# Transformer layer with parallel attention and mLSTM branches

A Trainium2 kernel in Tile, and a series of changes to it. Each change is traced through the code, then its result is given.

The outer loop takes 24 column chunks of `w_in`, two values of `slot` per chunk (`slot` = 2n + m), and `pe` multiplies each chunk with the transposed input, both split into high and low parts. `load` streams weights on the `sync` queue into the `raw` ring, and `split_hi` on `act` and `split_lo` on `dve` turn each raw tile into the two operands. `evacuate` takes a finished PSUM bank and spawns generators (`conv`, `gates`, `mlstm_head`, `gate_a`, `attend`, `gate_z`) that `run_side` advances by at most one step per value of `slot`. A last loop of eight passes multiplies the gated results by `w_out`, normalizes the rows and adds the input. Data dependences and the buffer slots of shared tags order the engines, and the kernel is built under `tc.manual_schedule()`, so the traces take each engine's work in code order.

## The inputs

The reference program's inputs, by name, type and shape:

~~~text
x: float32 [1, 256, 1024]
rel_bias: float32 [32, 8]
g_pre: float32 [1, 1024]
g_post: float32 [1, 1024]
w_in: float32 [1, 1024, 6144]
conv_w: float32 [1, 4, 1024]
conv_b: float32 [1, 1024]
wq_m: float32 [1, 256, 4, 4]
wk_m: float32 [1, 256, 4, 4]
wv_m: float32 [1, 256, 4, 4]
w_if: float32 [1, 3072, 8]
b_if: float32 [1, 8]
mh_norm: float32 [1, 1024]
skip: float32 [1, 1024]
w_out: float32 [1, 2048, 1024]
~~~

## The kernel

This version passes the check below.

~~~python
import math
from contextlib import ExitStack
import numpy as np
import concourse.bass as bass
import concourse.tile as tile
from concourse import mybir
from concourse._compat import with_exitstack
F32 = mybir.dt.float32
F32R = mybir.dt.float32r
AF = mybir.ActivationFunctionType
OP = mybir.AluOpType
PSUM = bass.MemoryType.PSUM
DRAM = bass.MemoryType.DRAM
P = 128
D = 1024
S = 256
KT = D // P
AH = 8
MH = 4
EH = 256
ROW = 6 * D
NEG = -1.0e30
REL_BUCKETS = 32
REL_MAX_DIST = 2048
RMS_EPS = 1e-6
LN_EPS = 1e-5
WAKE = 5
WAKE2 = 3
VWAIT = 1
CONV = (1, 3, 4, 5)
GATES = 9
HEADS = 17
HSTEP = 2
ASTEP = 2
def dram(ap, offset, dims):
    return bass.AP(tensor=ap.tensor, offset=ap.offset + offset, ap=[list(d) for d in dims])
@with_exitstack
def hybrid_layer(ctx, tc, x, rel_bias, g_pre, g_post, w_in, conv_w, conv_b, wq_m, wk_m, wv_m,
                 w_if, b_if, mh_norm, skip, w_out, onehot, out):
    nc = tc.nc
    pe, act, dve, pool = nc.tensor, nc.scalar, nc.vector, nc.gpsimd
    cst = ctx.enter_context(tc.tile_pool(name="cst", bufs=1))
    wts = ctx.enter_context(tc.tile_pool(name="wts", bufs=3))
    wrk = ctx.enter_context(tc.tile_pool(name="wrk", bufs=2))
    psm = ctx.enter_context(tc.tile_pool(name="psm", bufs=8, space=PSUM))
    drm = ctx.enter_context(tc.tile_pool(name="drm", bufs=1, space=DRAM))
    ctx.enter_context(tc.manual_schedule())
    def bank(name):
        return psm.tile([P, 512], F32, tag="bank", name=name)
    def raw_tile(name):
        return wts.tile([P, 2048], F32, tag="raw", name=name)
    def half_kb(name, n):
        return wrk.tile([P, n], F32, tag="kb2", name=name, bufs=6)
    chunks = [("m", c, 4 * D + 256 * c) for c in range(4)]
    chunks += [("g", c, 3 * D + 256 * c) for c in range(4)]
    for pr in range(4):
        if pr == 3:
            chunks += [("z", c, 5 * D + 256 * c) for c in range(4)]
        chunks += [(kind, pr, base + 256 * pr) for kind, base in (("q", 0), ("k", D), ("v", 2 * D))]
    NIN = len(chunks)
    NALL = NIN + 8
    raws, his, los = {}, {}, {}
    def load(n, parts=1):
        if n >= NALL:
            return
        r = raws[n] = raw_tile("raw%d" % n)
        if n < NIN:
            r = r.rearrange("p (k c) -> p k c", c=256)
            w = KT // parts
            for i in range(parts):
                nc.sync.dma_start(r[:, i * w:(i + 1) * w, :],
                                  dram(w_in, i * w * P * ROW + chunks[n][2],
                                       [[ROW, P], [P * ROW, w], [1, 256]]))
        else:
            nc.sync.dma_start(r.rearrange("p (k c) -> p k c", c=D),
                              dram(w_out, order[n - NIN] * P * D, [[D, P], [P * D, 2], [1, D]]))
    def split_hi(n, i, parts=2):
        if n >= NALL:
            return
        if i == 0:
            his[n] = wts.tile([P, 2048], F32R, tag="hi", name="hi%d" % n)
        w = 2048 // parts
        sl = slice(i * w, (i + 1) * w)
        act.copy(his[n][:, sl], raws[n][:, sl])
    def split_lo(n, i, parts=2):
        if n >= NALL or n < 0:
            return
        if i == 0:
            los[n] = wts.tile([P, 2048], F32R, tag="lo", name="lo%d" % n)
        w = 2048 // parts
        sl = slice(i * w, (i + 1) * w)
        dve.tensor_tensor(los[n][:, sl], raws[n][:, sl], his[n][:, sl].bitcast(F32), OP.subtract)
    order = [8, 10, 12, 14, 0, 2, 4, 6]
    big = ctx.enter_context(tc.tile_pool(name="big", bufs=1))
    vecs = cst.tile([64, P], F32, name="vecs")
    xin = big.tile([P, 2, D], F32, tag="qp", name="xin")
    nc.scalar.dma_start(vecs[0:8, :], dram(g_pre, 0, [[P, 8], [1, P]]))
    def load_x(c):
        for t in range(2):
            nc.sync.dma_start(xin[:, t, c * 512:(c + 1) * 512],
                              dram(x, t * P * D + c * 512, [[D, P], [1, 512]]))
    load_x(0)
    load_x(1)
    load(0, parts=4)
    load(1, parts=2)
    ones = cst.tile([P, 256], F32, name="ones")
    dve.memset(ones, 1.0)
    ident = cst.tile([P, P], F32, name="ident")
    pool.affine_select(ident, ones[:, 0:P], pattern=[[1, P]], compare_op=OP.is_equal, fill=0.0,
                       base=0, channel_multiplier=-1)
    nhalf = cst.tile([P, 2], F32, name="nhalf")
    pool.memset(nhalf, -0.5)
    wake = wrk.tile([P, 2], F32, name="wake")
    act.activation(wake, ones[:, 0:2], AF.Silu)
    def stay_awake(n):
        wk = bank("wake")
        for _ in range(n):
            pe.matmul(wk[:, 0:P], ones[:, 0:P], ones[:, 0:P], start=True, stop=True)
    stay_awake(WAKE)
    cols = cst.tile([P, 64], F32, name="cols")
    hhi = cst.tile([P, KT, S], F32R, name="hhi")
    hlo = cst.tile([P, KT, S], F32R, name="hlo")
    xc = big.tile([P, KT, S], F32, tag="xc", name="xc")
    hp = {}
    def turn(k0):
        for k in range(k0, k0 + 4):
            hp[k] = bank("hp")
        for t in range(2):
            if k0 == 0 and t == 1:
                vp = bank("vp")
                pe.transpose(vp[:, 0:8], vecs[0:8, :], ident[0:8, 0:8])
                dve.tensor_copy(cols[:, 0:8], vp[:, 0:8])
            for k in range(k0, k0 + 4):
                pe.transpose(hp[k][:, t * P:(t + 1) * P], xin[:, t, k * P:(k + 1) * P], ident)
        for k in range(k0, k0 + 4):
            act.activation(hhi[:, k, :], hp[k][:, 0:S], AF.Copy, scale=cols[:, k:k + 1])
            dve.scalar_tensor_tensor(hlo[:, k, :], hp[k][:, 0:S], cols[:, k:k + 1],
                                     hhi[:, k, :].bitcast(F32), op0=OP.mult, op1=OP.subtract)
            if k % 2 == 1:
                split_hi(0, k // 2, parts=4)
                split_lo(0, k // 2, parts=4)
    rcol = cst.tile([P, 2], F32, name="rcol")
    rbc = cst.tile([P, S], F32, name="rbc")
    def rms_sums():
        junk = xc.rearrange("p a b -> p (a b)")
        ss = wrk.tile([P, 2], F32, name="ss")
        for t in range(2):
            act.activation(junk[:, t * D:(t + 1) * D], xin[:, t, :], AF.Square,
                           accum_out=ss[:, t:t + 1])
        return ss
    def rms_root(ss):
        dve.tensor_scalar(ss, ss, 1.0 / D, RMS_EPS, op0=OP.mult, op1=OP.add)
        pool.tensor_tensor(rcol, ss, nhalf, OP.pow)
    def rms_diag():
        dg = half_kb("dg", S)
        for t in range(2):
            dve.tensor_scalar(dg[:, t * P:(t + 1) * P], ident, rcol[:, t:t + 1], None, op0=OP.mult)
        return dg
    def rms_spread(dg):
        rp = bank("rp")
        pe.matmul(rp[:, 0:S], ones[:, 0:P], dg, start=True, stop=True)
        dve.tensor_copy(rbc, rp[:, 0:S])
    wgt = cst.tile([P, 16, 32], F32, name="wgt")
    sel = cst.tile([P, 8], F32, name="sel")
    bif = cst.tile([MH, 2], F32, name="bif")
    bd = big.tile([P, 16, P], F32R, tag="ym0", name="bd").bitcast(F32)
    bda, bdv = bd[:, 0:8, :], bd[:, 8:16, :]
    bias = cst.tile([P, AH, S], F32, name="bias")
    xm = big.tile([P, KT, S + 3], F32, tag="xm", name="xm")
    v1 = big.tile([P, 2, MH, EH + 1], F32, tag="v1", name="v1")
    tmp = big.tile([P, KT, S], F32, tag="ym1", name="tmp").rearrange("p a b -> p (a b)")
    wb = cst.tile([P, 3, 8, 4], F32, name="wb")
    wk32 = tmp[0:32, 0:128].rearrange("p (t n) -> p t n", n=16)
    wif32 = tmp[0:32, 128:896].rearrange("p (t n) -> p t n", n=32)
    relm = cst.tile([REL_BUCKETS + 1, AH], F32, name="relm")
    oneh = tmp[0:REL_BUCKETS + 1, 896:1280]
    blk = cst.tile([P, 32], F32, name="blk")
    blt = cst.tile([32, P], F32, name="blt")
    def setup_early():
        pool.affine_select(blk, ones[:, 0:32], pattern=[[-4, 32]], compare_op=OP.is_ge, fill=0.0,
                           base=0, channel_multiplier=1)
        pool.affine_select(blk, blk, pattern=[[4, 32]], compare_op=OP.is_ge, fill=0.0,
                           base=3, channel_multiplier=-1)
        pool.affine_select(blt, ones[0:32, 0:P], pattern=[[1, P]], compare_op=OP.is_ge, fill=0.0,
                           base=0, channel_multiplier=-4)
        pool.affine_select(blt, blt, pattern=[[-1, P]], compare_op=OP.is_ge, fill=0.0,
                           base=3, channel_multiplier=4)
        pool.memset(xm[:, :, 0:3], 0.0)
        pool.memset(v1[:, :, :, EH:EH + 1], 1.0)
        pool.memset(relm[REL_BUCKETS:REL_BUCKETS + 1, :], NEG)
    for o, v, n in ((8, conv_w, 32), (40, conv_b, 8), (48, mh_norm, 8), (56, skip, 8)):
        nc.sync.dma_start(vecs[o:o + n, :], dram(v, 0, [[P, n], [1, P]]))
    for i, w in enumerate((wq_m, wk_m, wv_m)):
        nc.sync.dma_start(wb[:, i], dram(w, 0, [[4, P], [512, 8], [1, 4]]))
    nc.sync.dma_start(wk32, dram(wk_m, 0, [[16, 32], [512, 8], [1, 16]]))
    load(2)
    nc.sync.dma_start(wif32, dram(w_if, 0, [[32, 32], [1024, 24], [1, 32]]))
    nc.sync.dma_start(bif, dram(b_if, 0, [[1, MH], [MH, 2]]))
    nc.sync.dma_start(relm[0:REL_BUCKETS, :], rel_bias)
    nc.sync.dma_start(oneh, onehot)
    def setup():
        pool.memset(wgt, 0.0)
        yield 1
        vp2 = bank("vp2")
        pe.transpose(vp2[:, 0:64], vecs, ident[0:64, 0:64])
        dve.tensor_copy(cols[:, 8:64], vp2[:, 8:64])
        dve.tensor_reduce(sel, ident.rearrange("p (j g) -> p g j", g=32)[:, 0:8, :],
                          axis=mybir.AxisListType.X, op=OP.add)
        yield 1
        kr = bank("kr")
        pe.matmul(kr[:, 0:128], blt, wk32.rearrange("p t n -> p (t n)"), start=True, stop=True)
        qk = half_kb("qk", 128).rearrange("p (t j o) -> p t j o", j=4, o=4)
        dve.tensor_tensor(qk, wb[:, 0].unsqueeze(2).to_broadcast([P, 8, 4, 4]),
                          kr[:, 0:128].rearrange("p (t j o) -> p t j o", j=4, o=4), OP.mult)
        aqk = cst.tile([P, 8, 4], F32, name="aqk")
        dve.tensor_reduce(aqk, qk, axis=mybir.AxisListType.X, op=OP.add)
        dve.tensor_scalar(aqk, aqk, EH ** -0.5, None, op0=OP.mult)
        for t in range(8):
            for dst, src in ((bda, aqk), (bdv, wb[:, 2])):
                pool.tensor_tensor(dst[:, t, :].rearrange("p (m j) -> p m j", j=4),
                                   src[:, t, :].unsqueeze(1).to_broadcast([P, 32, 4]),
                                   blk.unsqueeze(2).to_broadcast([P, 32, 4]), OP.mult)
        yield 1
        weff = tmp[:, 1664:1856].rearrange("p (i t g) -> p i t g", i=3, g=8)
        for i in range(3):
            wr = bank("wr")
            pe.matmul(wr[:, 0:256], blt, wif32[:, 8 * i:8 * i + 8, :].rearrange("p t n -> p (t n)"),
                      start=True, stop=True)
            wf = half_kb("wf", 256).rearrange("p (t g o) -> p t g o", g=8, o=4)
            dve.tensor_tensor(wf, wb[:, i].unsqueeze(2).to_broadcast([P, 8, 8, 4]),
                              wr[:, 0:256].rearrange("p (t o g) -> p t g o", g=8, o=4), OP.mult)
            dve.tensor_reduce(weff[:, i], wf, axis=mybir.AxisListType.X, op=OP.add)
            if i < 2:
                yield 1
        dve.tensor_tensor(wgt[:, 0:8, 0:8], weff[:, 0], weff[:, 1], OP.add)
        dve.tensor_copy(wgt[:, 8:16, 0:8], weff[:, 2])
        yield 1
        bp = bank("bp")
        pe.matmul(bp[0:AH, 0:384], relm, oneh, start=True, stop=True)
        brow = tmp[0:AH, 1280:1664]
        dve.tensor_copy(brow, bp[0:AH, 0:384])
        bdr = drm.tile([AH, 384], F32, name="bdr")
        nc.gpsimd.dma_start(bdr, brow)
        btp = drm.tile([AH, P, S], F32, name="btp")
        nc.gpsimd.dma_start(btp, dram(bdr, P - 1, [[384, AH], [-1, P], [1, S]]))
        nc.gpsimd.dma_start(bias, btp.rearrange("h p k -> p h k"))
    side = []
    def spawn(gen, at):
        side.append([at, gen])
    def run_side(slot):
        for item in list(side):
            if item[0] <= slot:
                wait = next(item[1], None)
                if wait is None:
                    side.remove(item)
                else:
                    item[0] = slot + wait
    ymh = yml = None
    dl = cst.tile([P, MH, 384], F32, name="dl")
    gc = cst.tile([P, 4, MH], F32, name="gc")
    qp = u = None
    def conv(c, ps):
        dve.tensor_tensor(xm[:, 2 * c:2 * c + 2, 3:], ps, rb2, OP.mult)
        yield CONV[c]
        cv = half_kb("cv", 512).rearrange("p (i n) -> p i n", n=S)
        for i in range(2):
            f = 2 * c + i
            act.activation(cv[:, i], xm[:, f, 0:S], AF.Copy, scale=cols[:, 8 + f:9 + f])
        yield 1
        for i in range(2):
            f = 2 * c + i
            for j in range(1, 4):
                dve.scalar_tensor_tensor(cv[:, i], xm[:, f, j:j + S],
                                         cols[:, 8 + 8 * j + f:9 + 8 * j + f], cv[:, i],
                                         op0=OP.mult, op1=OP.add)
            yield 1
            act.activation(xc[:, f, :], cv[:, i], AF.Silu, bias=cols[:, 40 + f:41 + f])
        yield VWAIT
        vps = bank("vps").rearrange("p (t n) -> p t n", n=EH)
        for t in range(2):
            for i in range(2):
                f = 2 * c + i
                pe.matmul(vps[:, t, i * P:(i + 1) * P], xm[:, f, 3 + t * P:3 + (t + 1) * P],
                          bdv[:, f, :], start=True, stop=True)
        dve.tensor_copy(v1[:, :, c, 0:EH], vps)
        yield 1
        qps = bank("qps").rearrange("p (a n) -> p a n", n=S)
        for i in range(2):
            pe.matmul(qps[:, i, :], bda[:, 2 * c + i, :], xc[:, 2 * c + i, :], start=True, stop=True)
        act.copy(qp[:, 2 * c:2 * c + 2, :], qps)
    def row(name):
        return cst.tile([MH, S], F32, name=name)
    def gates():
        gp = bank("gp")
        for n in range(16):
            g = n % 4
            rhs = xc[:, n, :] if n < 8 else xm[:, n - 8, 3:]
            pe.matmul(gp[32 * g:32 * g + 32, 0:S], wgt[:, n, :], rhs, start=n < 4, stop=n >= 12,
                      tile_position=(0, 32 * g))
        gsb = half_kb("gsb", S)
        act.copy(gsb, gp[:, 0:S])
        yield 1
        gif = bank("gif").rearrange("p (a n) -> p a n", n=S)
        for a in range(2):
            pe.matmul(gif[0:MH, a, :], sel[:, 4 * a:4 * a + 4], gsb, start=True, stop=True)
        fb, lf, fc, ar, nm = [row(n) for n in ("fb", "lf", "fc", "ar", "nm")]
        mx, gd = lf, fb
        dve.tensor_scalar(fb, gif[0:MH, 1, :], bif[:, 1:2], None, op0=OP.add)
        dve.scalar_tensor_tensor(lf, fb, -1.0, fb, op0=OP.mult, op1=OP.min)
        yield 1
        act.activation(lf, lf, AF.Exp)
        act.activation(lf, lf, AF.Ln, bias=1.0)
        yield 1
        dve.scalar_tensor_tensor(lf, fb, 0.0, lf, op0=OP.min, op1=OP.subtract)
        dve.tensor_tensor_scan(fc, ones[0:MH, :], lf, 0.0, OP.mult, OP.add)
        dve.scalar_tensor_tensor(ar, gif[0:MH, 0, :], bif[:, 0:1], fc, op0=OP.add, op1=OP.subtract)
        dve.tensor_tensor_scan(mx, ones[0:MH, :], ar, 0.0, OP.mult, OP.max)
        dve.tensor_scalar(nm, mx, -1.0, None, op0=OP.mult)
        dve.tensor_tensor(fb, fc, mx, OP.add)
        yield 1
        act.activation(gd, fb, AF.Exp, scale=-1.0)
        mdr = drm.tile([MH, S], F32, name="mdr")
        nc.gpsimd.dma_start(mdr, nm)
        nc.gpsimd.dma_start(dl[:, :, 0:S], dram(mdr, 0, [[0, P], [S, MH], [1, S]]))
        nc.gpsimd.dma_start(dl[:, :, S:], dram(mdr, P, [[0, P], [S, MH], [1, P]]))
        for o in (0, S):
            pool.affine_select(dl[:, :, o:o + P], dl[:, :, o:o + P], pattern=[[0, MH], [1, P]],
                               compare_op=OP.is_ge, fill=NEG, base=0, channel_multiplier=-1)
        yield 1
        cp = bank("cp")
        for i, (src, t) in enumerate(((ar, 0), (ar, 1), (gd, 0), (gd, 1))):
            pe.transpose(cp[:, 4 * i:4 * i + 4], src[:, t * P:(t + 1) * P], ident[0:MH, 0:MH])
        dve.tensor_copy(gc, cp[:, 0:16].rearrange("p (a h) -> p a h", h=MH))
    def mlstm_head(h):
        act.activation(dl[:, h, 0:S], dl[:, h, 0:S], AF.Exp, bias=gc[:, 0, h:h + 1])
        act.activation(dl[:, h, S:], dl[:, h, S:], AF.Exp, bias=gc[:, 1, h:h + 1])
        yield 1
        sp = bank("sp")
        for i in range(2):
            f = 2 * h + i
            pe.matmul(sp[:, 0:S], xc[:, f, 0:P], qp[:, f, :], start=i == 0, stop=i == 1)
        for i in range(2):
            f = 2 * h + i
            pe.matmul(sp[:, S:384], xc[:, f, P:], qp[:, f, P:], start=i == 0, stop=i == 1)
        g = half_kb("gmat", 384)
        dve.tensor_tensor(g, sp[:, 0:384], dl[:, h, :], OP.mult)
        yield 1
        st = wrk.tile([P, 2, 6], F32, name="st")
        mv = wrk.tile([P, 2, 2], F32, name="mv")
        den = wrk.tile([P, 2], F32, name="den")
        nps = []
        for t in range(2):
            n = bank("nps")
            pe.matmul(n[:, 0:EH + 1], g[:, t * P:(t + 1) * P], v1[:, 0, h, :], start=True, stop=t == 0)
            if t:
                pe.matmul(n[:, 0:EH + 1], g[:, S:], v1[:, 1, h, :], start=False, stop=True)
            nps.append(n)
        for t in range(2):
            dve.bn_stats(st[:, t, :], nps[t][:, 0:EH])
            dve.tensor_copy(den[:, t:t + 1], nps[t][:, EH:EH + 1])
            dve.bn_aggr(mv[:, t, :], st[:, t, :])
        al = wrk.tile([P, 2], F32, name="al")
        dve.scalar_tensor_tensor(al, den, -1.0, gc[:, 2:4, h], op0=OP.mult, op1=OP.max)
        dve.tensor_tensor(al, al, den, OP.max)
        dve.scalar_tensor_tensor(al, al, LN_EPS, al, op0=OP.mult, op1=OP.mult)
        dve.tensor_tensor(al, al, mv[:, :, 1], OP.add)
        pool.tensor_tensor(al, al, nhalf, OP.pow)
        be = wrk.tile([P, 2], F32, name="be")
        dve.scalar_tensor_tensor(be, mv[:, :, 0], -1.0, al, op0=OP.mult, op1=OP.mult)
        yield 1
        hn = wrk.tile([P, 2, EH], F32, name="hn")
        for t in range(2):
            act.activation(hn[:, t, :], nps[t][:, 0:EH], AF.Identity, bias=be[:, t:t + 1],
                           scale=al[:, t:t + 1])
        for e in range(2):
            f = 2 * h + e
            pool.tensor_scalar(u[:, f, :], xc[:, f, :], cols[:, 56 + f:57 + f], None, op0=OP.mult)
        yield 1
        ht = bank("ht").rearrange("p (e n) -> p e n", n=S)
        for e in range(2):
            for t in range(2):
                pe.transpose(ht[:, e, t * P:(t + 1) * P], hn[:, t, e * P:(e + 1) * P], ident)
        for e in range(2):
            f = 2 * h + e
            dve.scalar_tensor_tensor(u[:, f, :], ht[:, e, :], cols[:, 48 + f:49 + f], u[:, f, :],
                                     op0=OP.mult, op1=OP.add)
    gs, yah = {}, {}
    yal = cst.tile([P, 8, S], F32R, name="yal")
    ym = {}
    gq = {}
    rb2 = rbc.unsqueeze(1).to_broadcast([P, 2, S])
    def attend(h):
        qt, kt, vn = [gq[h // 2][:, i] for i in range(3)]
        i = h % 2
        sp = bank("as")
        pe.matmul(sp[:, 0:S], qt[:, i, P:], kt[:, i, :], start=True, stop=True)
        pe.matmul(sp[:, S:384], qt[:, i, 0:P], kt[:, i, 0:P], start=True, stop=True)
        e = half_kb("ae", 384)
        mn = wrk.tile([P, 2], F32, name="amn")
        rs = wrk.tile([P, 2], F32, name="ars")
        parts = ((0, 0, S), (1, S, 384))
        for a, o, z in parts:
            dve.tensor_tensor_reduce(e[:, o:z], sp[:, o:z], bias[:, h, S - (z - o):], -1.0, 3.0e38,
                                     OP.add, OP.min, mn[:, a:a + 1])
        yield 1
        for a, o, z in parts:
            act.activation(e[:, o:z], e[:, o:z], AF.Exp, scale=-1.0, bias=mn[:, a:a + 1],
                           accum_out=rs[:, a:a + 1])
        yield 1
        dve.reciprocal(rs, rs)
        for a, o, z in parts:
            dve.tensor_scalar(e[:, o:z], e[:, o:z], rs[:, a:a + 1], None, op0=OP.mult)
        yield 1
        tp = bank("atp")
        for n, o in enumerate((S, 0, P)):
            pe.transpose(tp[:, n * P:(n + 1) * P], e[:, o:o + P], ident)
        pt = half_kb("apt", 384)
        act.copy(pt, tp[:, 0:384])
        yield 1
        op = bank("ao")
        pe.matmul(op[:, 0:S], vn[:, 0, i * P:(i + 1) * P], pt[:, 0:S], start=True, stop=False)
        pe.matmul(op[:, P:S], vn[:, 1, i * P:(i + 1) * P], pt[:, S:], start=False, stop=True)
        y = half_kb("ay", S)
        dve.tensor_tensor(y, op[:, 0:S], gs[h], OP.mult)
        yield 1
        yah[h] = big.tile([P, S], F32R, tag="ya%d" % h, name="yah")
        act.copy(yah[h], y)
        yield 1
        dve.tensor_tensor(yal[:, h, :], y, yah[h].bitcast(F32), OP.subtract)
    def gate_a(c, ps):
        g = half_kb("g", 512).rearrange("p (a n) -> p a n", n=S)
        dve.tensor_tensor(g, ps, rb2, OP.mult)
        yield 1
        for i in range(2):
            h = 2 * c + i
            gs[h] = big.tile([P, S], F32, tag="ya%d" % h, name="gs")
            act.activation(gs[h], g[:, i], AF.Silu)
    def gate_z(c, ps):
        if c == 0:
            ym["h"] = big.tile([P, 8, S], F32R, tag="v1", name="ymh")
            ym["l"] = big.tile([P, 8, S], F32R, tag="ym0", name="yml")
        z = half_kb("zs", 512).rearrange("p (a n) -> p a n", n=S)
        dve.tensor_tensor(z, ps, rb2, OP.mult)
        yield 1
        act.activation(z, z, AF.Silu)
        f = slice(2 * c, 2 * c + 2)
        yield 1
        dve.tensor_tensor(z, z, u[:, f, :], OP.mult)
        yield 1
        act.copy(ym["h"][:, f, :], z)
        yield 1
        dve.tensor_tensor(ym["l"][:, f, :], z, ym["h"][:, f, :].bitcast(F32), OP.subtract)
    def evacuate(n, ps, slot):
        kind, c, _ = chunks[n]
        if kind == "m":
            spawn(conv(c, ps), slot)
            if c == 3:
                spawn(gates(), slot + GATES)
                for h in range(MH):
                    spawn(mlstm_head(h), slot + HEADS + HSTEP * h)
        elif kind == "z":
            spawn(gate_z(c, ps), slot)
        else:
            if kind == "g":
                spawn(gate_a(c, ps), slot)
            elif kind == "q":
                gq[c] = big.tile([P, 3, 2, S], F32, tag=("ym1", "xm", "ym1", "xm")[c], name="qkv")
                dve.scalar_tensor_tensor(gq[c][:, 0], ps, P ** -0.5, rb2, op0=OP.mult, op1=OP.mult)
            elif kind == "k":
                dve.tensor_tensor(gq[c][:, 1], ps, rb2, OP.mult)
            else:
                for t in range(2):
                    act.activation(gq[c][:, 2, t], ps[:, t], AF.Copy, scale=rcol[:, t:t + 1])
                spawn(attend(2 * c), slot + 1)
                spawn(attend(2 * c + 1), slot + ASTEP)
    def project(ps, n, m, ks, first, last):
        hi = his[n].rearrange("p (k c) -> p k c", c=256)
        lo = los[n].rearrange("p (k c) -> p k c", c=256)
        pairs = ((hi, hhi), (hi, hlo), (lo, hhi))
        for j in ks:
            wt, ht = pairs[j]
            for k in range(KT):
                a, b = wt[:, k, m * P:(m + 1) * P], ht[:, k, :]
                if chunks[n][0] == "v":
                    a, b = ht[:, k, m * P:(m + 1) * P], wt[:, k, :]
                pe.matmul(ps[:, m, :], a, b, start=first and j == ks[0] and k == 0,
                          stop=last and j == ks[-1] and k == KT - 1, skip_group_check=n == 0)
    def project_first(ps, k0):
        hi = his[0].rearrange("p (k c) -> p k c", c=256)
        lo = los[0].rearrange("p (k c) -> p k c", c=256)
        for j, (wt, ht) in enumerate(((hi, hhi), (hi, hlo), (lo, hhi))):
            for k in range(k0, k0 + 2):
                for i in range(2):
                    pe.matmul(ps[:, i, :], wt[:, k, i * P:(i + 1) * P], ht[:, k, :],
                              start=k == 0 and i == 0 and j == 0,
                              stop=k == 7 and i == 1 and j == 2, skip_group_check=True)
    def split_next(n, m):
        split_hi(n + 2, m)
        if m == 0:
            if n > 0:
                split_lo(n + 1, 1)
        else:
            split_lo(n + 2, 0)
        if m == 0 and n == 0:
            load(3)
        elif m == 0:
            load(n + 3)
    turn(0)
    stay_awake(WAKE2)
    turn(4)
    setup_early()
    slot = 0
    done = []
    for n in range(NIN):
        ps = bank("proj").rearrange("p (m n) -> p m n", n=S)
        for m in range(2):
            if n == 2 and m == 0:
                rms_spread(dg)
                qp = u = big.tile([P, KT, S], F32, tag="qp", name="qp")
            while done and n > 1:
                evacuate(*done.pop(0), slot)
            run_side(slot)
            if n == 0:
                if m == 0:
                    project_first(ps, 0)
                    project_first(ps, 2)
                    split_hi(1, 0)
                    split_hi(1, 1)
                    ss0 = rms_sums()
                    split_lo(1, 0)
                    split_lo(1, 1)
                    rms_root(ss0)
                    dg = rms_diag()
                    spawn(setup(), 1)
                else:
                    project_first(ps, 4)
                    project_first(ps, 6)
            else:
                project(ps, n, m, (0, 1, 2), True, True)
            split_next(n, m)
            slot += 1
        done.append((n, ps))
    pieces = ((0, 0, 512), (0, 512, 512), (1, 0, 512), (1, 512, 256), (1, 768, 256))
    acc = []
    def multiply_out(j, p):
        n = NIN + j
        t, c, w = pieces[p]
        for i in range(2):
            f = (order[j] + i) % 8
            yh, yl = (yah[f], yal[:, f]) if order[j] < 8 else (ym["h"][:, f], ym["l"][:, f])
            for q, (yt, wt) in enumerate(((yh, his[n]), (yl, his[n]), (yh, los[n]))):
                pe.matmul(acc[p][:, 0:w], yt[:, t * P:(t + 1) * P], wt[:, i * D + c:i * D + c + w],
                          start=j == 0 and i == 0 and q == 0, stop=j == 7 and i == 1 and q == 2)
    steps = [(((j,), (0, 1)), ((j,), (2, 3, 4))) for j in range(6)]
    steps += [(((6,), (0, 1)), ((7,), (0, 1))), (((6, 7), (2,)), ((6, 7), (3, 4)))]
    xr = go = None
    def finish(p, first, last):
        t, c, w = pieces[p]
        a = acc[p][:, 0:w]
        sq = half_kb("sq", 512)
        act.activation(sq[:, 0:w], a, AF.Square, accum_out=ss[t][:, p:p + 1])
        if first:
            dve.tensor_scalar(ms[t], ss[t][:, p:p + 1], 1.0 / D, RMS_EPS, op0=OP.mult, op1=OP.add)
        else:
            dve.tensor_scalar(ms[t], ss[t][:, p:p + 1], 1.0 / D, ms[t], op0=OP.mult, op1=OP.add)
        dve.tensor_tensor(ob[:, t, c:c + w], a, go[:, c:c + w], OP.mult)
        if last:
            pool.tensor_tensor(ms[t], ms[t], nhalf[:, 0:1], OP.pow)
    def store(t, c, w, queue):
        o = ob[:, t, c:c + w]
        dve.scalar_tensor_tensor(o, o, ms[t], xr[:, t, c:c + w], op0=OP.mult, op1=OP.add)
        queue.dma_start(dram(out, t * P * D + c, [[D, P], [1, w]]), o)
    ss = [wrk.tile([P, 8], F32, name="oss") for _ in range(2)]
    ms = [wrk.tile([P, 1], F32, name="oms") for _ in range(2)]
    for j in range(8):
        for m in range(2):
            while done:
                evacuate(*done.pop(0), slot)
            run_side(slot)
            if not acc:
                acc = [bank("acc%d" % p) for p in range(5)]
            js, ps = steps[j][m]
            for p in ps:
                for jj in js:
                    multiply_out(jj, p)
                if j == 7 and m == 0:
                    finish(0, True, False)
                    finish(1, False, True)
                    store(0, 0, 512, nc.sync)
                    store(0, 512, 512, nc.sync)
                elif j == 7:
                    finish(p - 1, p == 3, False)
            split_next(NIN + j, m)
            slot += 1
        if j == 3:
            xr = big.tile([P, 2, D], F32, tag="xc", name="xr")
            nc.sync.dma_start(xr, dram(x, 0, [[D, P], [P * D, 2], [1, D]]))
            go = big.tile([P, D], F32, tag="ym1", name="go")
            nc.sync.dma_start(go[:, 0:D], dram(g_post, 0, [[0, P], [1, D]]))
            ob = big.tile([P, 2, D], F32, tag="qp", name="ob")
    assert not side
    finish(4, False, True)
    store(1, 0, 384, nc.sync)
    store(1, 384, 384, nc.scalar)
    store(1, 768, 256, nc.sync)
_INS = ["x", "rel_bias", "g_pre", "g_post", "w_in", "conv_w", "conv_b", "wq_m", "wk_m", "wv_m",
        "w_if", "b_if", "mh_norm", "skip", "w_out"]
_OUT = ((1, S, D), "float32")
def _distance_onehot():
    hot = np.zeros((REL_BUCKETS + 1, 384), np.float32)
    half = REL_BUCKETS // 2
    for j in range(384):
        n = 255 - j
        if n < 0:
            b = REL_BUCKETS
        elif n < half:
            b = n
        else:
            b = half + int(math.log(n / half) / math.log(REL_MAX_DIST / half) * (REL_BUCKETS - half))
            b = min(b, REL_BUCKETS - 1)
        hot[b, j] = 1.0
    return hot
def kernel(**inputs):
    import concourse.bacc as _bacc
    import concourse.tile as _tile
    from concourse.bass_utils import run_bass_kernel_spmd as _run
    nc = _bacc.Bacc("TRN2", target_bir_lowering=False, num_devices=1)
    arrays, args = {}, []
    for name in _INS:
        a = np.ascontiguousarray(inputs[name])
        arrays["in_%s_dram" % name] = a
        args.append(nc.dram_tensor("in_%s_dram" % name, a.shape, mybir.dt.from_np(a.dtype),
                                   kind="ExternalInput").ap())
    hot = _distance_onehot()
    arrays["in_onehot_dram"] = hot
    args.append(nc.dram_tensor("in_onehot_dram", hot.shape, F32, kind="ExternalInput").ap())
    args.append(nc.dram_tensor("out_0_dram", _OUT[0], F32, kind="ExternalOutput").ap())
    with _tile.TileContext(nc) as tc:
        hybrid_layer(tc, *args)
    r = _run(nc, [arrays], core_ids=[0])
    return r.results[0]["out_0_dram"]
~~~

## The check

Each version is built for the chip and then run in the instruction-level simulator with its race detector on. The run must end, and the outputs must be finite and agree with the reference within bounds. A version can fail by a data race (a PSUM bank conflict among them), a semaphore race, a deadlock, NaN or inf, wrong values, a read of memory that it has not written, or a refusal by the build. The simulator fills memory that was never written with NaN and refuses most reads of bytes that still belong to an earlier tile. Tile gives a tile its slot at its first write; tiles of one tag take their slots in the order in which the code first writes them, while other ready work may be reordered; a deadlock over slots is found when the kernel is built.

## Change 1, to the kernel above

~~~diff
--- before.py
+++ after.py
@@ -126,12 +126,12 @@
         for k in range(k0, k0 + 4):
             hp[k] = bank("hp")
         for t in range(2):
-            if k0 == 0 and t == 1:
-                vp = bank("vp")
-                pe.transpose(vp[:, 0:8], vecs[0:8, :], ident[0:8, 0:8])
-                dve.tensor_copy(cols[:, 0:8], vp[:, 0:8])
             for k in range(k0, k0 + 4):
                 pe.transpose(hp[k][:, t * P:(t + 1) * P], xin[:, t, k * P:(k + 1) * P], ident)
+        if k0 == 0:
+            vp = bank("vp")
+            pe.transpose(vp[:, 0:8], vecs[0:8, :], ident[0:8, 0:8])
+            dve.tensor_copy(cols[:, 0:8], vp[:, 0:8])
         for k in range(k0, k0 + 4):
             act.activation(hhi[:, k, :], hp[k][:, 0:S], AF.Copy, scale=cols[:, k:k + 1])
             dve.scalar_tensor_tensor(hlo[:, k, :], hp[k][:, 0:S], cols[:, k:k + 1],
@@ -144,9 +144,9 @@
     def rms_sums():
         junk = xc.rearrange("p a b -> p (a b)")
         ss = wrk.tile([P, 2], F32, name="ss")
-        for t in range(2):
-            act.activation(junk[:, t * D:(t + 1) * D], xin[:, t, :], AF.Square,
-                           accum_out=ss[:, t:t + 1])
+        act.activation(junk[:, 0:D], xin[:, 0, :], AF.Square, accum_out=ss[:, 0:1])
+        dve.scalar_tensor_tensor(junk[:, D:], xin[:, 1, :], 1.0, xin[:, 1, :], op0=OP.mult,
+                                 op1=OP.mult, accum_out=ss[:, 1:2])
         return ss
     def rms_root(ss):
         dve.tensor_scalar(ss, ss, 1.0 / D, RMS_EPS, op0=OP.mult, op1=OP.add)
@@ -167,6 +167,7 @@
     bda, bdv = bd[:, 0:8, :], bd[:, 8:16, :]
     bias = cst.tile([P, AH, S], F32, name="bias")
     xm = big.tile([P, KT, S + 3], F32, tag="xm", name="xm")
+    qp = big.tile([P, KT, S], F32, name="qp")
     v1 = big.tile([P, 2, MH, EH + 1], F32, tag="v1", name="v1")
     tmp = big.tile([P, KT, S], F32, tag="ym1", name="tmp").rearrange("p a b -> p (a b)")
     wb = cst.tile([P, 3, 8, 4], F32, name="wb")
~~~

The `vecs` transpose moves after both `xin` transpose passes, the second half's sum of squares in `rms_sums` moves from `act` to `dve`, and an extra `qp` tile is declared in `big`. Two things are to be checked: whether the extra `qp` tile leaves the slot of tag `qp` free for `xin` and the later `qp`, and whether `accum_out` fills `ss[:, 1:2]` before `rms_root` reads it.

The added line `qp = big.tile([P, KT, S], F32, name="qp")` gives no tag, so it falls under its own name, `qp`. At 8 × 256 × 4 bytes it is 8 KiB per partition, the size of `xin`, so the tag does not grow. No instruction writes this tile: `qp = u = None` rebinds the name before any generator runs, and at n = 2 the name gets the tile that is used. A buffer slot is taken at a first write, so only `xin`, the later `qp` and `ob` use it. `xin` is last read by `rms_sums` at `slot` 0, and `conv(0)` first writes `qp` at `slot` 10.

In `rms_sums`, `act` sums 1024 squares into `ss[:, 0:1]`. The `dve` instruction forms `xin` × 1.0 × `xin` over the other 1024 columns and sends its sum to `ss[:, 1:2]`. `rms_root` begins with `dve.tensor_scalar(ss, ss, 1.0 / D, RMS_EPS, ...)`, issued after both. It reads both columns and so depends on both writers.

The moved `vecs` transpose still fills `cols[:, 0:8]` ahead of the `hhi` loop that reads it.

Verdict: it passes the check.

Result: the version passed the check.

## Change 2, to the kernel above

~~~diff
--- before.py
+++ after.py
@@ -48,7 +48,7 @@
     def bank(name):
         return psm.tile([P, 512], F32, tag="bank", name=name)
     def raw_tile(name):
-        return wts.tile([P, 2048], F32, tag="raw", name=name)
+        return wts.tile([P, 2048], F32, tag="raw", name=name, bufs=4)
     def half_kb(name, n):
         return wrk.tile([P, n], F32, tag="kb2", name=name, bufs=6)
     chunks = [("m", c, 4 * D + 256 * c) for c in range(4)]
@@ -93,7 +93,7 @@
     order = [8, 10, 12, 14, 0, 2, 4, 6]
     big = ctx.enter_context(tc.tile_pool(name="big", bufs=1))
     vecs = cst.tile([64, P], F32, name="vecs")
-    xin = big.tile([P, 2, D], F32, tag="qp", name="xin")
+    xin = raw_tile("xin").rearrange("p (t d) -> p t d", d=D)
     nc.scalar.dma_start(vecs[0:8, :], dram(g_pre, 0, [[P, 8], [1, P]]))
     def load_x(c):
         for t in range(2):
@@ -120,7 +120,7 @@
     cols = cst.tile([P, 64], F32, name="cols")
     hhi = cst.tile([P, KT, S], F32R, name="hhi")
     hlo = cst.tile([P, KT, S], F32R, name="hlo")
-    xc = big.tile([P, KT, S], F32, tag="xc", name="xc")
+    xc = big.tile([P, KT, S], F32, name="xc")
     hp = {}
     def turn(k0):
         for k in range(k0, k0 + 4):
@@ -167,6 +167,7 @@
     bda, bdv = bd[:, 0:8, :], bd[:, 8:16, :]
     bias = cst.tile([P, AH, S], F32, name="bias")
     xm = big.tile([P, KT, S + 3], F32, tag="xm", name="xm")
+    qp = big.tile([P, KT, S], F32, name="qp")
     v1 = big.tile([P, 2, MH, EH + 1], F32, tag="v1", name="v1")
     tmp = big.tile([P, KT, S], F32, tag="ym1", name="tmp").rearrange("p a b -> p (a b)")
     wb = cst.tile([P, 3, 8, 4], F32, name="wb")
@@ -258,7 +259,7 @@
     ymh = yml = None
     dl = cst.tile([P, MH, 384], F32, name="dl")
     gc = cst.tile([P, 4, MH], F32, name="gc")
-    qp = u = None
+    u = qp
     def conv(c, ps):
         dve.tensor_tensor(xm[:, 2 * c:2 * c + 2, 3:], ps, rb2, OP.mult)
         yield CONV[c]
@@ -303,8 +304,7 @@
         gif = bank("gif").rearrange("p (a n) -> p a n", n=S)
         for a in range(2):
             pe.matmul(gif[0:MH, a, :], sel[:, 4 * a:4 * a + 4], gsb, start=True, stop=True)
-        fb, lf, fc, ar, nm = [row(n) for n in ("fb", "lf", "fc", "ar", "nm")]
-        mx, gd = lf, fb
+        fb, lf, fc, ar, mx, nm, gd = [row(n) for n in ("fb", "lf", "fc", "ar", "mx", "nm", "gd")]
         dve.tensor_scalar(fb, gif[0:MH, 1, :], bif[:, 1:2], None, op0=OP.add)
         dve.scalar_tensor_tensor(lf, fb, -1.0, fb, op0=OP.mult, op1=OP.min)
         yield 1
@@ -501,24 +501,22 @@
                 split_lo(n + 1, 1)
         else:
             split_lo(n + 2, 0)
-        if m == 0 and n == 0:
-            load(3)
-        elif m == 0:
+        if m == 0 and n > 0:
             load(n + 3)
     turn(0)
     stay_awake(WAKE2)
     turn(4)
     setup_early()
     slot = 0
-    done = []
+    done = None
     for n in range(NIN):
         ps = bank("proj").rearrange("p (m n) -> p m n", n=S)
         for m in range(2):
-            if n == 2 and m == 0:
+            if n == 1 and m == 1:
                 rms_spread(dg)
-                qp = u = big.tile([P, KT, S], F32, tag="qp", name="qp")
-            while done and n > 1:
-                evacuate(*done.pop(0), slot)
+            if done is not None and (n, m) != (1, 0):
+                evacuate(*done, slot)
+                done = None
             run_side(slot)
             if n == 0:
                 if m == 0:
@@ -532,6 +530,7 @@
                     rms_root(ss0)
                     dg = rms_diag()
                     spawn(setup(), 1)
+                    load(3)
                 else:
                     project_first(ps, 4)
                     project_first(ps, 6)
@@ -539,7 +538,7 @@
                 project(ps, n, m, (0, 1, 2), True, True)
             split_next(n, m)
             slot += 1
-        done.append((n, ps))
+        done = (n, ps)
     pieces = ((0, 0, 512), (0, 512, 512), (1, 0, 512), (1, 512, 256), (1, 768, 256))
     acc = []
     def multiply_out(j, p):
@@ -574,8 +573,9 @@
     ms = [wrk.tile([P, 1], F32, name="oms") for _ in range(2)]
     for j in range(8):
         for m in range(2):
-            while done:
-                evacuate(*done.pop(0), slot)
+            if done is not None:
+                evacuate(*done, slot)
+                done = None
             run_side(slot)
             if not acc:
                 acc = [bank("acc%d" % p) for p in range(5)]
@@ -593,11 +593,11 @@
             split_next(NIN + j, m)
             slot += 1
         if j == 3:
-            xr = big.tile([P, 2, D], F32, tag="xc", name="xr")
+            xr = raw_tile("xr").rearrange("p (t d) -> p t d", d=D)
             nc.sync.dma_start(xr, dram(x, 0, [[D, P], [P * D, 2], [1, D]]))
-            go = big.tile([P, D], F32, tag="ym1", name="go")
+            go = raw_tile("go")
             nc.sync.dma_start(go[:, 0:D], dram(g_post, 0, [[0, P], [1, D]]))
-            ob = big.tile([P, 2, D], F32, tag="qp", name="ob")
+            ob = raw_tile("ob").rearrange("p (t d) -> p t d", d=D)
     assert not side
     finish(4, False, True)
     store(1, 0, 384, nc.sync)
~~~

The raw ring grows to four slots and also holds `xin`, `xr`, `go` and `ob`; `qp` is allocated early, `gates` gets separate rows, and early chunks are evacuated singly. Two things are to be checked: whether each raw tile's last read is issued before its slot's next tile is first written, and whether `rbc` is written before the first evacuation, now at `n == 1`, reads it.

The first writes to the raw ring run `xin`, `raws[0]`, `raws[1]`, `raws[2]`, which fill four slots, and then `load(3)`. That call stands after `rms_sums`, the last reader of `xin`, at `slot` 0. From n = 1, `load(n + 3)` has a slot once `raws[n - 1]` and the tiles before it are released. Chunks 0 and 1 are split entirely by the end of `slot` 0's inline calls, and from chunk 2 on the last split of chunk n − 1 is issued in `split_next(n - 2, 0)`.

At the tail, `xr` needs the slot of `raws[27]`, last split at j = 2. `go` needs that of `raws[28]`, last split at j = 3 before the DMA. `load(31)` follows `split_lo(29, 1)` inside the same `split_next`. `ob` is first written at j = 7, after `raws[30]` was finished at j = 5. Each wait points to work already issued.

`rms_spread(dg)` runs at n = 1, m = 1 and ends in `dve.tensor_copy(rbc, rp[:, 0:S])`. The test `(n, m) != (1, 0)` holds chunk 0 back until that same iteration, where `evacuate` comes after. The first `conv` step reads `rb2` later on the same `dve` queue, with the dependence on `rbc`.

Verdict: it passes the check.

Result: the version passed the check.

## Change 3, on top of change 2

~~~diff
--- before.py
+++ after.py
@@ -27,7 +27,7 @@
 WAKE = 5
 WAKE2 = 3
 VWAIT = 1
-CONV = (1, 3, 4, 5)
+CONV = (1, 2, 3, 4)
 GATES = 9
 HEADS = 17
 HSTEP = 2
@@ -464,7 +464,7 @@
             if kind == "g":
                 spawn(gate_a(c, ps), slot)
             elif kind == "q":
-                gq[c] = big.tile([P, 3, 2, S], F32, tag=("ym1", "xm", "ym1", "xm")[c], name="qkv")
+                gq[c] = big.tile([P, 3, 2, S], F32, tag=("ym1", "xm", "v1", "xm")[c], name="qkv")
                 dve.scalar_tensor_tensor(gq[c][:, 0], ps, P ** -0.5, rb2, op0=OP.mult, op1=OP.mult)
             elif kind == "k":
                 dve.tensor_tensor(gq[c][:, 1], ps, rb2, OP.mult)
~~~

Three `CONV` delays drop by one slot, and `gq[2]` moves from tag `ym1` to tag `v1`, which `ymh` also uses. Two things are to be checked: whether every `mlstm_head` read of `v1` can complete without work queued behind the first write of `gq[2]`, and whether both `attend` reads of `gq[2]` can complete without work queued behind the first write of `ymh`.

Chunk 3 is evacuated at `slot` 8, so with `HEADS = 17` and `HSTEP = 2` the heads start at 25, 27, 29 and 31. Each reads `v1` in its third step: 27, 29, 31 and 33. Chunk 14 is `q2`, evacuated at `slot` 30, and `evacuate` runs ahead of `run_side`. There `dve.scalar_tensor_tensor(gq[c][:, 0], ps, ...)` is the first write of `gq[2]` and needs the single slot of tag `v1`, still held by `v1`.

Releasing `v1` needs head 2's `nps` matmuls at 31. Their operand comes from `dve.tensor_tensor(g, sp[:, 0:384], dl[:, h, :], OP.mult)` at 30, issued after the blocked write on the same engine. The Trainium skill, in "PSUM — Partial Sum Buffer", states that the VectorE queue is strict FIFO. So `gq[2]` waits for `v1`, `v1` for the matmul, the matmul for `g`, and `g` for `gq[2]`.

The second place is sound: `attend(5)` copies `pt` on `act` at 39 just before `ymh` is written there. The weight stream stalls as well. `split_lo(16, 1)` sits behind the blocked write, so `load(20)` finds all four raw slots held by chunks 16 to 19.

Verdict: it deadlocks.

Result: the version deadlocked.

~~~text
DeadlockException: Deadlock detected!
Tile raw20_1721 (needed by I-1722, InstDMACopy from kernel.py::71) is waiting for a slot of tag 'raw' of pool 'wts' (bufs=4); all of that tag's slots are held by raw16_1258, raw17_1371, raw18_1495, raw19_1610.
Tile qkv_1443 (needed by I-1444, InstTensorScalarPtr from kernel.py::468) is waiting for a slot of tag 'v1' of pool 'big' (bufs=1); all of that tag's slots are held by v1_116.
If the tiles on a line above must be live at the same time, raise bufs= for their tag or give some of them another tag.
  line 638, in kernel: with _tile.TileContext(nc) as tc:
~~~

## Change 4, to the kernel above

~~~diff
--- before.py
+++ after.py
@@ -60,14 +60,16 @@
     NIN = len(chunks)
     NALL = NIN + 8
     raws, his, los = {}, {}, {}
-    def load(n, parts=1):
+    def load(n, parts=1, only=None):
         if n >= NALL:
             return
-        r = raws[n] = raw_tile("raw%d" % n)
+        if n not in raws:
+            raws[n] = raw_tile("raw%d" % n)
+        r = raws[n]
         if n < NIN:
             r = r.rearrange("p (k c) -> p k c", c=256)
             w = KT // parts
-            for i in range(parts):
+            for i in only or range(parts):
                 nc.sync.dma_start(r[:, i * w:(i + 1) * w, :],
                                   dram(w_in, i * w * P * ROW + chunks[n][2],
                                        [[ROW, P], [P * ROW, w], [1, 256]]))
@@ -93,8 +95,8 @@
     order = [8, 10, 12, 14, 0, 2, 4, 6]
     big = ctx.enter_context(tc.tile_pool(name="big", bufs=1))
     vecs = cst.tile([64, P], F32, name="vecs")
-    xin = big.tile([P, 2, D], F32, tag="qp", name="xin")
-    nc.scalar.dma_start(vecs[0:8, :], dram(g_pre, 0, [[P, 8], [1, P]]))
+    xin = raw_tile("xin").rearrange("p (t d) -> p t d", d=D)
+    nc.gpsimd.dma_start(vecs[0:8, :], dram(g_pre, 0, [[P, 8], [1, P]]))
     def load_x(c):
         for t in range(2):
             nc.sync.dma_start(xin[:, t, c * 512:(c + 1) * 512],
~~~

`xin` moves into the three-slot raw ring, the `vecs[0:8]` load moves to the `gpsimd` queue, and `load` gains an `only` argument that no call uses. Two things are to be checked: whether the `vecs[0:8]` load lands before `turn(0)` transposes it, and whether `load(2)` can get a raw slot given that `rms_sums` reads `xin` later in the code.

The `vecs[0:8, :]` DMA is now the first instruction on the `gpsimd` queue, so nothing stands ahead of it, and `vecs` has a `cst` slot of its own. `pe.transpose(vp[:, 0:8], vecs[0:8, :], ident[0:8, 0:8])` reads those rows and therefore waits for that DMA's completion. The Trainium skill, in "DMA: Bandwidth & Descriptors", states that the full increment of 16 means all data landed, on a software-generated queue as on a hardware one.

The ring has three slots, and `xin`, `raws[0]` and `raws[1]` fill them. `load(2)` is traced before `turn(0)`, so it blocks the `sync` queue until a slot is released. Behind it on `sync` are the `wif32`, `bif`, `relm` and `oneh` loads, which `setup` and `gates` read later, and the later weight loads. The transposes, the splits of chunks 0 and 1 and `rms_sums` need `xin`, `raws[0]`, `raws[1]` and `vecs[0:8]`, all issued ahead of `load(2)`. Those reads run on `pe`, `act` and `dve`, finish without anything behind `load(2)` on `sync`, and release the slots for `load(2)` and `load(3)`.

With `only` at `None`, `only or range(parts)` still yields every part.

Verdict: it passes the check.

Result: the version passed the check.

## Change 5, on top of change 2

~~~diff
--- before.py
+++ after.py
@@ -27,11 +27,10 @@
 WAKE = 5
 WAKE2 = 3
 VWAIT = 1
-CONV = (1, 3, 4, 5)
-GATES = 9
-HEADS = 17
+GATES = 6
+HEADS = 13
 HSTEP = 2
-ASTEP = 2
+ASTEP = 3
 def dram(ap, offset, dims):
     return bass.AP(tensor=ap.tensor, offset=ap.offset + offset, ap=[list(d) for d in dims])
 @with_exitstack
@@ -60,14 +59,16 @@
     NIN = len(chunks)
     NALL = NIN + 8
     raws, his, los = {}, {}, {}
-    def load(n, parts=1):
+    def load(n, parts=1, only=None):
         if n >= NALL:
             return
-        r = raws[n] = raw_tile("raw%d" % n)
+        if n not in raws:
+            raws[n] = raw_tile("raw%d" % n)
+        r = raws[n]
         if n < NIN:
             r = r.rearrange("p (k c) -> p k c", c=256)
             w = KT // parts
-            for i in range(parts):
+            for i in only or range(parts):
                 nc.sync.dma_start(r[:, i * w:(i + 1) * w, :],
                                   dram(w_in, i * w * P * ROW + chunks[n][2],
                                        [[ROW, P], [P * ROW, w], [1, 256]]))
@@ -94,14 +95,15 @@
     big = ctx.enter_context(tc.tile_pool(name="big", bufs=1))
     vecs = cst.tile([64, P], F32, name="vecs")
     xin = raw_tile("xin").rearrange("p (t d) -> p t d", d=D)
-    nc.scalar.dma_start(vecs[0:8, :], dram(g_pre, 0, [[P, 8], [1, P]]))
+    nc.gpsimd.dma_start(vecs[0:8, :], dram(g_pre, 0, [[P, 8], [1, P]]))
     def load_x(c):
         for t in range(2):
             nc.sync.dma_start(xin[:, t, c * 512:(c + 1) * 512],
                               dram(x, t * P * D + c * 512, [[D, P], [1, 512]]))
     load_x(0)
+    load(0, parts=4, only=(0, 1))
     load_x(1)
-    load(0, parts=4)
+    load(0, parts=4, only=(2, 3))
     load(1, parts=2)
     ones = cst.tile([P, 256], F32, name="ones")
     dve.memset(ones, 1.0)
@@ -126,12 +128,12 @@
         for k in range(k0, k0 + 4):
             hp[k] = bank("hp")
         for t in range(2):
-            if k0 == 0 and t == 1:
-                vp = bank("vp")
-                pe.transpose(vp[:, 0:8], vecs[0:8, :], ident[0:8, 0:8])
-                dve.tensor_copy(cols[:, 0:8], vp[:, 0:8])
             for k in range(k0, k0 + 4):
                 pe.transpose(hp[k][:, t * P:(t + 1) * P], xin[:, t, k * P:(k + 1) * P], ident)
+        if k0 == 0:
+            vp = bank("vp")
+            pe.transpose(vp[:, 0:8], vecs[0:8, :], ident[0:8, 0:8])
+            dve.tensor_copy(cols[:, 0:8], vp[:, 0:8])
         for k in range(k0, k0 + 4):
             act.activation(hhi[:, k, :], hp[k][:, 0:S], AF.Copy, scale=cols[:, k:k + 1])
             dve.scalar_tensor_tensor(hlo[:, k, :], hp[k][:, 0:S], cols[:, k:k + 1],
@@ -144,9 +146,9 @@
     def rms_sums():
         junk = xc.rearrange("p a b -> p (a b)")
         ss = wrk.tile([P, 2], F32, name="ss")
-        for t in range(2):
-            act.activation(junk[:, t * D:(t + 1) * D], xin[:, t, :], AF.Square,
-                           accum_out=ss[:, t:t + 1])
+        act.activation(junk[:, 0:D], xin[:, 0, :], AF.Square, accum_out=ss[:, 0:1])
+        dve.scalar_tensor_tensor(junk[:, D:], xin[:, 1, :], 1.0, xin[:, 1, :], op0=OP.mult,
+                                 op1=OP.mult, accum_out=ss[:, 1:2])
         return ss
     def rms_root(ss):
         dve.tensor_scalar(ss, ss, 1.0 / D, RMS_EPS, op0=OP.mult, op1=OP.add)
@@ -262,7 +264,7 @@
     u = qp
     def conv(c, ps):
         dve.tensor_tensor(xm[:, 2 * c:2 * c + 2, 3:], ps, rb2, OP.mult)
-        yield CONV[c]
+        yield 1
         cv = half_kb("cv", 512).rearrange("p (i n) -> p i n", n=S)
         for i in range(2):
             f = 2 * c + i
@@ -437,7 +439,7 @@
             act.activation(gs[h], g[:, i], AF.Silu)
     def gate_z(c, ps):
         if c == 0:
-            ym["h"] = big.tile([P, 8, S], F32R, tag="v1", name="ymh")
+            ym["h"] = big.tile([P, 8, S], F32R, tag="ym1", name="ymh")
             ym["l"] = big.tile([P, 8, S], F32R, tag="ym0", name="yml")
         z = half_kb("zs", 512).rearrange("p (a n) -> p a n", n=S)
         dve.tensor_tensor(z, ps, rb2, OP.mult)
@@ -464,7 +466,7 @@
             if kind == "g":
                 spawn(gate_a(c, ps), slot)
             elif kind == "q":
-                gq[c] = big.tile([P, 3, 2, S], F32, tag=("ym1", "xm", "ym1", "xm")[c], name="qkv")
+                gq[c] = big.tile([P, 3, 2, S], F32, tag=("ym1", "xm", "v1", "xm")[c], name="qkv")
                 dve.scalar_tensor_tensor(gq[c][:, 0], ps, P ** -0.5, rb2, op0=OP.mult, op1=OP.mult)
             elif kind == "k":
                 dve.tensor_tensor(gq[c][:, 1], ps, rb2, OP.mult)
@@ -485,15 +487,15 @@
                     a, b = ht[:, k, m * P:(m + 1) * P], wt[:, k, :]
                 pe.matmul(ps[:, m, :], a, b, start=first and j == ks[0] and k == 0,
                           stop=last and j == ks[-1] and k == KT - 1, skip_group_check=n == 0)
-    def project_first(ps, k0):
+    def project_first(ps, k0, j):
         hi = his[0].rearrange("p (k c) -> p k c", c=256)
         lo = los[0].rearrange("p (k c) -> p k c", c=256)
-        for j, (wt, ht) in enumerate(((hi, hhi), (hi, hlo), (lo, hhi))):
-            for k in range(k0, k0 + 2):
-                for i in range(2):
-                    pe.matmul(ps[:, i, :], wt[:, k, i * P:(i + 1) * P], ht[:, k, :],
-                              start=k == 0 and i == 0 and j == 0,
-                              stop=k == 7 and i == 1 and j == 2, skip_group_check=True)
+        wt, ht = ((hi, hhi), (hi, hlo), (lo, hhi))[j]
+        for k in range(k0, k0 + 4):
+            for i in range(2):
+                pe.matmul(ps[:, i, :], wt[:, k, i * P:(i + 1) * P], ht[:, k, :],
+                          start=k == 0 and i == 0 and j == 0, stop=k == 7 and i == 1 and j == 2,
+                          skip_group_check=True)
     def split_next(n, m):
         split_hi(n + 2, m)
         if m == 0:
@@ -520,20 +522,20 @@
             run_side(slot)
             if n == 0:
                 if m == 0:
-                    project_first(ps, 0)
-                    project_first(ps, 2)
+                    for j in range(3):
+                        project_first(ps, 0, j)
                     split_hi(1, 0)
                     split_hi(1, 1)
                     ss0 = rms_sums()
                     split_lo(1, 0)
+                    rms_root(ss0)
                     split_lo(1, 1)
-                    rms_root(ss0)
                     dg = rms_diag()
                     spawn(setup(), 1)
                     load(3)
                 else:
-                    project_first(ps, 4)
-                    project_first(ps, 6)
+                    for j in range(3):
+                        project_first(ps, 4, j)
             else:
                 project(ps, n, m, (0, 1, 2), True, True)
             split_next(n, m)
~~~

Conv, gate, head and attention delays change, `gq[2]` and `ymh` swap tags, the first loads interleave, `project_first` loops by operand pair, and one row sum moves to `dve`. Two things are to be checked: whether `xc`, `gc` and `dl` are written before `gates` and `mlstm_head` read them, and whether `v1` and `gq[0]` are last read before `gq[2]` and `ymh` take their slots.

Chunk 3 is evacuated at `slot` 8. With a wait of 1, `conv(3)` writes the last of `xc` at 12 and of `qp` at 14. `GATES = 6` starts `gates` at 14, where its matmuls read `xc`. Its fifth step, at 18, fills `dl`, and its sixth, at 19, fills `gc`. `HEADS = 13` starts the heads at 21, 23, 25 and 27, and a head's first step reads `dl` and `gc`, two or more values of `slot` later.

A head reads `v1` in its third step, so the reads are at 23, 25, 27 and 29. `gq[2]` is first written when chunk 14 is evacuated, at 30, with all of them issued. `gq[0]` belongs to attention heads 0 and 1, started at 23 and 25 under `ASTEP = 3`. The `vn` reads come four steps on, at 27 and 29. `gate_z(0)` starts at 36 and first writes `ymh` into `ym1` at 39.

The split loads still write parts 0 to 3 of `raws[0]`. `project_first` still has one first matmul with `start` and one last with `stop`, so the bank sums the same products.

Verdict: it passes the check.

Result: the version passed the check.

## Change 6, on top of change 2

~~~diff
--- before.py
+++ after.py
@@ -27,7 +27,7 @@
 WAKE = 5
 WAKE2 = 3
 VWAIT = 1
-CONV = (1, 3, 4, 5)
+CONV = (1, 2, 3, 4)
 GATES = 9
 HEADS = 17
 HSTEP = 2
@@ -304,7 +304,8 @@
         gif = bank("gif").rearrange("p (a n) -> p a n", n=S)
         for a in range(2):
             pe.matmul(gif[0:MH, a, :], sel[:, 4 * a:4 * a + 4], gsb, start=True, stop=True)
-        fb, lf, fc, ar, mx, nm, gd = [row(n) for n in ("fb", "lf", "fc", "ar", "mx", "nm", "gd")]
+        fb, lf, fc, ar, nm = [row(n) for n in ("fb", "lf", "fc", "ar", "nm")]
+        mx, gd = lf, fb
         dve.tensor_scalar(fb, gif[0:MH, 1, :], bif[:, 1:2], None, op0=OP.add)
         dve.scalar_tensor_tensor(lf, fb, -1.0, fb, op0=OP.mult, op1=OP.min)
         yield 1
~~~

Three `CONV` delays drop by one slot, and in `gates` the rows `mx` and `gd` become aliases of `lf` and `fb` again. Two things are to be checked: whether every read of the old `lf` and `fb` values precedes the writes through `mx` and `gd`, and whether the earlier `conv` steps still find `cols`, `bdv`, `bda` and free `kb2` slots when they run.

In `gates` the last read of `fb`'s gate value and the last update of `lf` are one line, `dve.scalar_tensor_tensor(lf, fb, 0.0, lf, op0=OP.min, op1=OP.subtract)`. The scan into `fc` is then the last reader of that `lf`. The scan that writes `mx` reads `ones` and `ar` and comes two instructions later on `dve`. `nm` and `dve.tensor_tensor(fb, fc, mx, OP.add)` consume `mx`, and nothing reads it afterwards. `act.activation(gd, fb, AF.Exp, scale=-1.0)` works in place, element by element, and only the `cp` transposes read the row after it.

`setup` fills `cols[:, 8:64]` at `slot` 2 and `bda` and `bdv` at 3. The convs are spawned at 3, 4, 6 and 8, so they read `cols` at 4, 6, 9 and 12, `bdv` at 8, 10, 13 and 16, and `bda` one later each. In `kb2`, `cv` for c = 0 to 3 is first written at 4, 6, 9 and 12 and last read at 7, 9, 12 and 15. Each `wf` is reduced within its step, and each `g` lives for one step. At most two of the six slots hold unread data at any of these writes.

Verdict: it passes the check.

Result: the version passed the check.

## Change 7, to the kernel above

~~~diff
--- before.py
+++ after.py
@@ -48,7 +48,7 @@
     def bank(name):
         return psm.tile([P, 512], F32, tag="bank", name=name)
     def raw_tile(name):
-        return wts.tile([P, 2048], F32, tag="raw", name=name)
+        return wts.tile([P, 2048], F32, tag="raw", name=name, bufs=4)
     def half_kb(name, n):
         return wrk.tile([P, n], F32, tag="kb2", name=name, bufs=6)
     chunks = [("m", c, 4 * D + 256 * c) for c in range(4)]
@@ -93,7 +93,7 @@
     order = [8, 10, 12, 14, 0, 2, 4, 6]
     big = ctx.enter_context(tc.tile_pool(name="big", bufs=1))
     vecs = cst.tile([64, P], F32, name="vecs")
-    xin = big.tile([P, 2, D], F32, tag="qp", name="xin")
+    xin = raw_tile("xin").rearrange("p (t d) -> p t d", d=D)
     nc.scalar.dma_start(vecs[0:8, :], dram(g_pre, 0, [[P, 8], [1, P]]))
     def load_x(c):
         for t in range(2):
~~~

The raw ring grows from three slots to four, and `xin` becomes its first tile instead of sharing tag `qp` with `qp` and `ob`. Two things are to be checked: whether the fourth raw slot fits in SBUF while tag `qp` keeps its own slot, and whether every read of `xin`, including `rms_sums`, is issued before `load(3)`, which needs a released slot.

Per partition, `wts` takes four raw slots, three `hi` and three `lo` at 8 KiB each: 80 KiB. `cst` comes to 50,784 bytes, with `hhi`, `hlo`, `bias` and `yal` at 8 KiB apiece. `wrk` comes to 17,152 bytes, of which `kb2` is 12 KiB. `big` comes to 57,472 bytes, with `qp` kept at 8 KiB for `qp` and `ob`. The sum is 207,328 bytes, about 202.5 KiB. The Trainium skill, in "SBUF — State Buffer", gives about 208 KiB usable of the 224 KiB, so the pools fit.

The first writes to `raw` are `xin`, `raws[0]`, `raws[1]` and `raws[2]`, one per slot, so `load(2)` waits for no slot. `load(3)` is the fifth. It is called from `split_next(0, 0)`, at the end of `slot` 0. By then `turn(0)` and `turn(4)` have issued all sixteen transposes of `xin`, and `rms_sums` has issued both `AF.Square` reads. None of those reads needs `raws[3]`, so the slot of `xin` is released without it. After that, `load(n + 3)` has a slot once `raws[n - 1]` and the tiles before it are released, and their reads were issued earlier.

Verdict: it passes the check.

Result: the version passed the check.
